# A change to a kernel

A Trainium2 kernel in raw Bass for eight cores. Each change is traced through the code before it is run; then its result is given, and at the end why.

## The inputs

From the reference program:

~~~python
D_MODEL = 1024
BATCH = 8
SEQ = 2048
DEPTH = 2
DEC_BATCH = 128
DEC_SEQ = 8
PAST_LEN = 16384
PAGE_SIZE = 128
SSD_HEAD_DIM = 64
SSD_INNER = D_MODEL
SSD_HEADS = SSD_INNER // SSD_HEAD_DIM
SSD_GROUPS = 4
SSD_STATE = 128
SSD_CONV = 4
SSD_CHUNK = 128
D_XBC = SSD_INNER + 2 * SSD_GROUPS * SSD_STATE
D_SC = D_MODEL
SC_CONV = 3
D_FF = 2816
N_MOD = 9
EPS = 1e-6
D_PROJ = SSD_INNER + D_XBC + SSD_HEADS + 3 * D_SC + 2 * D_MODEL
kernel_name = "hybrid_ssd_shortconv_adaln_decoder_step"
def setup_inputs(seed: int = 0) -> dict:
    key = jax.random.key(seed)
    ks = iter(jax.random.split(key, 40))
    nrm = lambda shape, s: jax.random.normal(next(ks), shape, jnp.float32) * s
    gain = lambda shape: 1.0 + nrm(shape, 0.02)
    dt0 = jnp.exp(jax.random.uniform(next(ks), (DEPTH, SSD_HEADS), jnp.float32,
                                     np.log(1e-3), np.log(1e-1)))
    a0 = jax.random.uniform(next(ks), (DEPTH, SSD_HEADS), jnp.float32, 1.0, 16.0)
    return {
        "x_prompt": nrm((BATCH, SEQ, D_MODEL), 1.0),
        "x_sample": nrm((DEC_BATCH, DEC_SEQ, D_MODEL), 1.0),
        "c_prompt": nrm((BATCH, D_MODEL), 1.0),
        "c_sample": nrm((DEC_BATCH, D_MODEL), 1.0),
        "state_ssm": nrm((DEPTH, DEC_BATCH, SSD_HEADS, SSD_HEAD_DIM, SSD_STATE), 0.3),
        "state_conv_ssd": nrm((DEPTH, DEC_BATCH, SSD_CONV - 1, D_XBC), 1.0),
        "state_conv_short": nrm((DEPTH, DEC_BATCH, SC_CONV - 1, D_SC), 1.0),
        "w_ada": nrm((DEPTH, D_MODEL, N_MOD * D_MODEL), 0.5 * D_MODEL ** -0.5),
        "b_ada": nrm((DEPTH, N_MOD * D_MODEL), 0.02),
        "norm_ffn1": gain((DEPTH, D_MODEL)),
        "norm_mix": gain((DEPTH, D_MODEL)),
        "norm_ffn2": gain((DEPTH, D_MODEL)),
        "ffn1_w_gu": nrm((DEPTH, D_MODEL, 2 * D_FF), D_MODEL ** -0.5),
        "ffn1_w_down": nrm((DEPTH, D_FF, D_MODEL), D_FF ** -0.5),
        "ffn2_w_gu": nrm((DEPTH, D_MODEL, 2 * D_FF), D_MODEL ** -0.5),
        "ffn2_w_down": nrm((DEPTH, D_FF, D_MODEL), D_FF ** -0.5),
        "w_in": nrm((DEPTH, D_MODEL, D_PROJ), D_MODEL ** -0.5),
        "ssd_conv_w": nrm((DEPTH, SSD_CONV, D_XBC), SSD_CONV ** -0.5),
        "ssd_conv_b": nrm((DEPTH, D_XBC), 0.02),
        "ssd_dt_bias": dt0 + jnp.log(-jnp.expm1(-dt0)),
        "ssd_a_log": jnp.log(a0),
        "ssd_d": gain((DEPTH, SSD_HEADS)),
        "ssd_norm": gain((DEPTH, SSD_INNER)),
        "w_out_ssd": nrm((DEPTH, SSD_INNER, D_MODEL), SSD_INNER ** -0.5),
        "sc_conv_w": nrm((DEPTH, SC_CONV, D_SC), SC_CONV ** -0.5),
        "w_out_sc": nrm((DEPTH, D_SC, D_MODEL), D_SC ** -0.5),
        "w_o": nrm((DEPTH, D_MODEL, D_MODEL), D_MODEL ** -0.5),
        "norm_final": gain((D_MODEL,)),
    }
~~~

## The kernel

This version passes the check below. Parts that the changes do not touch are left out, as marked.

~~~python
import numpy as np
from contextlib import ExitStack
import concourse.bass as bass
import concourse.mybir as mybir
from concourse.bass_utils import run_bass_kernel_spmd
F32 = mybir.dt.float32
BF16 = mybir.dt.bfloat16
AF = mybir.ActivationFunctionType
ALU = mybir.AluOpType
NCORES = 8
D = 1024
DFF = 2816
NJ = DFF // 128
LP = 2048
NS = 16
# ... lines 16 to 19 left out
WB = 256
NSLOT = 5
# ... lines 22 to 24 left out
B_OSSD, B_OSC, B_WO, NMIXB = NWIN, NWIN + 4, NWIN + 8, NWIN + 12
SMP = 4
NT = [512, 512, 512, 512, 128]
# ... lines 28 to 53 left out
    def then_inc(self, sig, *names, by=1):
        sig.count += by
        for n in names:
            if self.eng.e is None:
                assert n not in sig.at, n
                sig.at[n] = sig.count
            else:
                assert sig.at[n] == sig.count, n
        if self.ins is not None:
            self.ins.then_inc(sig.h, by)
class Eng:
# ... lines 65 to 67 left out
    def wait_ge(self, sig, name):
        if self.e is None:
            return
        v = sig.count if name is PREV else sig.at[name]
        if v > self.seen.get(sig, 0):
            self.seen[sig] = v
            self.e.wait_ge(sig.h, v)
    def matmul(self, out, lhsT, rhs, start, stop):
        return Ins(self, self.e and self.e.matmul(out, lhsT=lhsT, rhs=rhs, start=start, stop=stop))
# ... lines 77 to 94 left out
    def dma(self, out, in_):
        return Ins(self, self.e and self.e.dma_start(out=out, in_=in_))
class Arena:
# ... lines 98 to 102 left out
    def alloc(self, name, shape, dtype, at=None):
# ... lines 104 to 106 left out
        if at is None:
            at = (self.off + 63) // 64 * 64
            self.off = at + size
        assert at % 32 == 0 and at + size <= self.end, (name, at + size)
# ... lines 111 to 116 stand in the diff
    def __init__(self):
        self.ring = []
# ... lines 119 to 128 left out
    def ffn(self, l, which, tiles, lead, late, mods):
# ... lines 130 to 132 left out
        while jb < NBLK:
            n = lead if jb == 0 and lead else 1
# ... lines 135 to 141 stand in the diff
                self.npair += 1
            if mods and n == 1:
                items.append(self.mod(*mods.pop(0)))
            jb += n
        order = [(m, si) for m in range(8 - late) for si in range(len(tiles))]
        order += [(m, si) for si in range(len(tiles)) for m in range(8 - late, 8)]
# ... lines 148 to 159 left out
    def mixer(self, l, nmods):
        table, n = {}, 0
        for k in range(4):
# ... lines 163 to 166 left out
            base += [("wo", m) for m in range(8)]
            blocks, uses = {}, {}
            for s, (kind, m) in enumerate(base):
                out = []
# ... lines 171 to 177 stand in the diff
                blk = first[kind] // WB + m // 2 if kind in first else {"osc": B_OSC, "ossd": B_OSSD, "wo": B_WO}[kind] + m // 2
                if m % 2 == 0 and kind not in ("gsc", "osc", "gssd", "ossd"):
                    blocks[kind] = self.block("mix", l, blk)
                elif m % 2 == 0 and kind in ("gsc", "gssd"):
                    blocks[kind] = self.block("mix", l, blk)
# ... lines 183 to 195 left out
            for blk, (kk, s, nn) in uses.items():
                if blk is not None:
                    table[kk, s] = [t + (True,) if t[0] == nn else t for t in table[kk, s]]
# ... lines 199 to 205 stand in the diff
    at, pace = (SMP_CHUNK_AT, 1.0) if c == SMP else CHUNK_AT[c]
    return at + int(r * pace + 0.5)
def chunks_at(k, s):
    return [(c, r) for c in list(range(4)) + ([SMP] if k == 0 else []) for r in range(16) if step_slot(c, r) == s]
def seqs_at(k, s):
    return [(b, s - t) for b, t in SEQ_AT[k] if 0 <= s - t < 6]
CAST_GRP = ((C_XBC // WB, 8), (C_Z // WB, 4), (C_SCB // WB, 12), (C_GSC // WB, 4), (B_OSC, 4), (C_GSSD // WB, 4), (B_OSSD, 4), (B_WO, 4))
def cast_grp(b):
    for g, (lo, n) in enumerate(CAST_GRP):
# ... lines 215 to 218 left out
def build_program():
# ... lines 220 to 223 left out
        return nc.dram_tensor(name, list(shape), F32, kind="ExternalInput").ap()
    def dout(name, shape):
        return nc.dram_tensor(name, list(shape), F32, kind="ExternalOutput").ap()
    def dscr(name, shape, dt):
        return nc.dram_tensor(name, list(shape), dt, kind="Internal").ap()
# ... lines 229 to 234 left out
    s0A_in = din("s0A_in", [2, NS, 1024, 128])
# ... lines 236 to 256 left out
    ssm_s_out = dout("ssm_s_out", [2, NS, 1024, 128])
# ... lines 258 to 265 left out
    def pb(b, n=512, off=0):
        return psum[:, b * 512 + off:b * 512 + off + n]
# ... lines 268 to 282 left out
    ones_b = A.alloc("ones_b", [128, 128], BF16)
# ... lines 284 to 296 left out
    n_sq = A.alloc("n_sq", [128, 512], BF16)
    h_tmp = A.alloc("h_tmp", [128, 256], F32)
    n_tmp = [A.alloc(f"n_tmp{i}", [128, 512], F32) for i in range(2)]
    n_rstd = A.alloc("n_rstd", [128, 512], F32)
    PQ = (A.off + 63) // 64 * 64
    REG = {}
    for ri, r in enumerate("PQ"):
        b0 = PQ + 18432 * ri
        REG[r] = [A.alloc(f"{r}0", [128, 8, 512], BF16, at=b0), A.alloc(f"{r}1", [128, 8, 512], BF16, at=b0 + 8192),
                  A.alloc(f"{r}S", [128, 8, 128], BF16, at=b0 + 16384)]
# ... lines 307 to 341 left out
    EXT = []
    for l in range(2):
        b0 = XB + (32768 if l == 0 else 0)
        EXT.append(dict(m1=A.alloc(f"m1_{l}", [128, 8, 512], BF16, at=b0),
# ... lines 346 to 350 left out
                        s0A=[A.alloc(f"s0A{i}_{l}", [128, 8, 128], F32, at=b0 + at) for i, at in enumerate((20480, 24576, 16384))],
# ... lines 352 to 363 left out
    pe_done, act_done, dve_done, pool_done = (sem(n) for n in ("pe_done", "act_done", "dve_done", "pool_done"))
    tab_in, cst_in, wdt_in = sem("tab_in"), sem("cst_in"), sem("wdt_in")
    x_in = [sem(f"x_in{k}") for k in range(5)]
    x_st = [sem(f"x_st{k}") for k in range(4)]
# ... lines 368 to 375 left out
    s0A_ld = [sem(f"s0A_ld{i}") for i in range(3)]
    s0T_ld = [sem(f"s0T_ld{i}") for i in range(3)]
    s0A_st = [sem(f"s0A_st{i}") for i in range(3)]
# ... lines 379 to 383 left out
    FF, MX, NG = {}, {}, {}
    FF[0, 0, 0] = plan.ffn(0, 0, SA, 2, 0, left)
    FF[0, 0, 1] = plan.ffn(0, 0, SB2, 0, 3, [])
    MX[0], NG[0] = plan.mixer(0, list(range(24, 32)))
# ... lines 388 to 392 left out
    MX[1], NG[1] = plan.mixer(1, [])
# ... lines 394 to 400 left out
    def grp_index(l, k, kind, m, q):
        for s in range(88):
            for n, kd, mm_, qq, blk, frees in MX[l][k, s]:
                if (kd, mm_, qq) == (kind, m, q):
                    return n
    def rb_index(l, k, c, half):
        at = 8 * k + 2 * c + half if c != SMP else 8 + half
# ... lines 408 to 417 stand in the diff
            table.setdefault(lo + t * (hi - lo) // n, []).append((jobs[t // 21], t % 21))
    def put(J, slots, table):
        for r, s in enumerate(slots):
            table.setdefault(s, []).append((J, r))
    last = None
    for l in range(2):
# ... lines 424 to 436 stand in the diff
        lay([j0, j1], 14 if l == 0 else 2, 84, t)
        t = JOBS[l, 0, 1] = {}
        jS = job(l, 1, SMP, "f1", l, RP, 2, 6, ("nm", (l, 0, 1), 7))
        lay([jS], 4, 40, t)
        j0 = job(l, 1, 0, "f1", l, RP, 0, 6, ("h", (l, 1, SMP), 7))
        put(j0, [46, 48, 50, 52, 54, 55, 56, 57, 57, 57, 58, 58] + [58] * 4 + [59] * 5, t)
        for k in range(4):
# ... lines 444 to 449 left out
            if k == 3:
                t.clear()
                put(J, [64, 64, 65, 65, 66, 66, 67, 67, 68, 68, 69, 70] + [71, 71, 72, 72, 73, 74, 75, 76, 77], t)
                j3 = job(l, 2, 3, "mx", l, RQ, 1, 6, ("nm", (l, 2, 2), 7))
# ... lines 454 to 457 left out
        jS = job(l, 2, SMP, "mx", l, RQ, 2, 6, ("nm", (l, 2, 3), 7))
# ... lines 459 to 463 left out
        if l == 0:
# ... lines 465 to 467 left out
            last = ("h", (1, 0, SMP), 7)
# ... lines 469 to 476 left out
    def x_wait(e, J, kc):
        l, i, k, st, sl = J["l"], J["i"], J["k"], J["st"], J["sl"]
# ... lines 479 to 486 left out
        elif k in (0, 1):
# ... lines 488 to 498 left out
    def slot_wait(pe, idx):
        if ring[idx][0] == "mix":
            pe.wait_ge(w_copy[idx % NSLOT], ("ld", idx))
        else:
            pe.wait_ge(w_cast[idx % NSLOT], ("ld", idx))
    def free_by(kind, q):
        if kind in ("dt", "z", "c", "gsc", "gssd") or (kind == "xbc" and q == SMP):
            return act_done
        return dve_done
    CHAIN = [(0, c) for c in range(4)] + [(0, SMP)] + [(k, c) for k in range(1, 4) for c in range(4)]
    def chunk(l, k, c):
        RP, RQ = regs(l)
        samp = c == SMP
        cols = slice(0, 128) if samp else slice(128 * c, 128 * c + 128)
        xcA, xcB, X = REG[RQ][0], REG[RQ][1], EXT[l]
        def src(m):
            if samp:
                return X["xbcs"][:, m, :]
            return (xcA[:, m, cols] if m < 8 else xcB[:, m - 8, cols])
        pq = c % 2 if not samp else 0
        tk = tok_s if samp else tok[:, c]
        def cp(g):
            if samp:
                return Cp_s[:, 4 * g:4 * g + 4, :]
            return Cp[g // 2][:, 4 * (g % 2):4 * (g % 2) + 4, :]
        i = CHAIN.index((k, c))
        before = (l,) + CHAIN[i - 1] if i else None
        two = [j for j in CHAIN[:i] if (j[1] % 2 if j[1] != SMP else 0) == pq]
        return dict(id=(l, k, c), l=l, k=k, samp=samp, cols=cols, src=src, xdt=xdt[pq], tok=tk, B=Btok_s if samp else Btok,
                    xd=xdtd_s if samp else xdtd, cp=cp, state=not samp and (k, c) != (0, 0), before=before, xfree=(l,) + two[-1] if two else None,
                    stb=(l,) + [j for j in CHAIN[:i] if j[1] != SMP][-1] if i else None,
                    Rb=[Rb[rb_index(l, k, c, h) % 3] for h in range(2)], rb=[rb_index(l, k, c, h) for h in range(2)],
                    sz=REG[RP][1], last=(not samp and c == 3))
# ... lines 532 to 537 left out
        for it in items:
# ... lines 539 to 546 left out
        return next(it for it in FF[l, which, g] if it[0] == "pair")[5]
    def wv(blk):
        return wview[blk % NSLOT]
# ... lines 550 to 574 left out
    LASTG, free_of = {}, {}
# ... lines 576 to 590 left out
    def before_in_bank4(c, what):
        order = sorted([(step_slot(i, 0), 0, i, "T") for i in range(4)] + [(step_slot(i, 13), 1, i, "gn") for i in range(4)])
# ... lines 593 to 595 left out
    cb4 = pb(6).rearrange("p (g f) -> p g f", g=4)
# ... lines 597 to 602 left out
    def pe_program(pe):
        def norm(J, r):
            if r == 10:
                l, i, k = J["id"]
                if J["bank"] == 5:
# ... lines 608 to 615 stand in the diff
                pe.wait_ge(act_done, ("scT",))
            if midx >= 6:
                pe.wait_ge(dve_done, ("modevac", midx - (6 if midx < 8 else 1)))
            for cc in range(2):
                for kc in range(8):
                    i = pe.matmul(pb(mod_bank(midx), 17, 17 * cc), wv(blk)[:, kc, 128 * cc:128 * cc + 128], scT[:, kc, :], kc == 0, kc == 7)
            i.then_inc(pe_done, ("modmm", midx), ("rel", blk))
        def ffn(l, which, g):
            tiles, i, seen = tiles_of(g), 2 * which, set()
            reg = regs(l)[0 if which == g else 1]
# ... lines 626 to 630 left out
            for s, it in in_order(FF[l, which, g]):
# ... lines 632 to 635 left out
                elif it[0] == "pair":
# ... lines 637 to 646 left out
                    for kc in range(8):
                        h_wait(pe, l, i, k, kc)
                        mm = pe.matmul(pb(p % 2, nt), wv(bg)[:, kc, 128 * jj:128 * jj + 128], H[:, kc, :], kc == 0, kc == 7)
# ... lines 650 to 653 left out
                    for kc in range(8):
                        mm = pe.matmul(pb(2 + p % 2, nt), wv(bu)[:, kc, 128 * jj:128 * jj + 128], H[:, kc, :], kc == 0, kc == 7)
                    mm.then_inc(pe_done, ("up", p), *([("rel", bu)] if done else []), *([("hdone", l, which, k)] if pend[si] == p else []))
                else:
                    _, m, si, w, d, done = it
                    k, nt = tiles[si], NT[tiles[si]]
                    pe.wait_ge(wd_in[w % 3], ("wd", w))
                    if d >= 2:
                        pe.wait_ge(dve_done, ("res", d - 2))
                    for j in range(NJ):
# ... lines 664 to 669 stand in the diff
            q = SMP if samp else k
            if r == 0:
                if C["before"] is not None:
                    pe.wait_ge(dve_done, ("xdtd", C["before"]))
                if samp or c == 0:
                    if C["stb"] is not None:
                        pe.wait_ge(dve_done, ("yn", C["stb"]))
                    pe.wait_ge(dve_done, ("tok", l, q))
                else:
                    what, i = before_in_bank4(c, "T")
# ... lines 680 to 691 stand in the diff
                if C["stb"] is not None:
                    pe.wait_ge(dve_done, ("supd", C["stb"], 1))
                pe.wait_ge(dve_done, ("tok", l, q))
                Mt = pb16(5, 512).rearrange("p (g f) -> p g f", g=4)
# ... lines 696 to 709 stand in the diff
                pe.wait_ge(dve_done, ("xdtd", cid))
                if half:
                    pe.wait_ge(dve_done, ("supd", cid, 0))
                for gg in range(2):
                    g = 2 * half + gg
                    i = pe.matmul(pb(5, 256, 256 * gg), C["B"][:, g, :], C["xd"][:, 4 * g:4 * g + 4, :].rearrange("p a b -> p (a b)"), True, True)
# ... lines 716 to 757 left out
        def seq(l, k, b, r):
            if r == 1:
                pe.wait_ge(s0T_ld[b % 3], ("s0T", l, b))
                pe.wait_ge(dve_done, ("evac", (l, 0, SMP), 1) if k == 0 else ("yn", (l, k, 3)))
                if b > 0:
                    pe.wait_ge(dve_done, ("ys", l, b - 1))
                t = s0T_of(l, b)
                for h in range(16):
                    pe.wait_ge(pool_done, ("cp", (l, 0, SMP), h // 4))
                    i = pe.matmul(yo8[64 * (h % 2):64 * (h % 2) + 64, h // 2, :], t[:, 64 * h:64 * h + 64], Cp_s[:, h, 8 * b:8 * b + 8], True, True)
                i.then_inc(pe_done, ("yo", l, b))
                pe.wait_ge(act_done, ("Bm", l, b))
                for half in range(2):
                    if b > 0:
                        pe.wait_ge(dve_done, ("sadd", l, b - 1, half))
                    for j in range(4 * half, 4 * half + 4):
                        i = pe.matmul(snp4[half][:, j % 4, :], xdtd_s[:, 2 * j:2 * j + 2, :].rearrange("p a b -> p (a b)"), EXT[l]["Bm"][:, j // 2, :], True, True)
                    i.then_inc(pe_done, ("snp", l, b, half))
        def group(l, k, n, kind, m, q, blk, frees):
            RP, RQ = regs(l)
            X, nt, ps = EXT[l], NT[q], psum[:, n % 4 * 512:n % 4 * 512 + NT[q]]
            if n >= 4:
                pe.wait_ge(free_of[l, n - 4], ("free", l, n - 4))
            if blk is not None:
                slot_wait(pe, blk)
            if kind == "mod":
                for cc in range(2):
                    for kc in range(8):
                        i = pe.matmul(pb(n % 4, 17, 17 * cc), wv(blk)[:, kc, 128 * cc:128 * cc + 128], scT[:, kc, :], kc == 0, kc == 7)
            elif kind == "dt":
                pe.wait_ge(wdt_in, ("wdt",))
                H = REG[RP][2] if q == SMP else REG[RP][0]
                for kc in range(8):
                    h_wait(pe, l, 1, q, kc)
                    i = pe.matmul(pbp(n % 4, 16, nt), wdt[:, l, 16 * kc:16 * kc + 16], H[:, kc, :], kc == 0, kc == 7)
            elif kind == "osc":
                H = X["vTs"] if q == SMP else X["vT"]
                for kc in range(8):
                    pe.wait_ge(dve_done, ("v", l, q, kc))
                    i = pe.matmul(ps, wv(blk)[:, kc, 128 * (m % 2):128 * (m % 2) + 128], H[:, kc, :], kc == 0, kc == 7)
            elif kind == "ossd":
                H = REG[RQ][2] if q == SMP else REG[RP][1]
                pe.wait_ge(dve_done, ("sfin", l) if q == SMP else ("yn", (l, k, 3)))
                for kc in range(8):
                    i = pe.matmul(ps, wv(blk)[:, kc, 128 * (m % 2):128 * (m % 2) + 128], H[:, kc, :], kc == 0, kc == 7)
            elif kind == "wo":
                H = X["m1s"] if q == SMP else X["m1"]
                for kc in range(8):
                    pe.wait_ge(pool_done, ("m1", l, q, kc))
                    i = pe.matmul(ps, wv(blk)[:, kc, 128 * (m % 2):128 * (m % 2) + 128], H[:, kc, :], kc == 0, kc == 7)
            else:
                H = REG[RP][2] if q == SMP else REG[RP][0]
                for kc in range(8):
                    i = pe.matmul(ps, wv(blk)[:, kc, 128 * (m % 2):128 * (m % 2) + 128], H[:, kc, :], kc == 0, kc == 7)
            names = [("grp", l, n)]
            if frees:
                names.append(("rel", blk))
# ... lines 815 to 820 stand in the diff
                    for J, r in JOBS["mix", l, k].get(s, []):
                        norm(J, r)
                    for c, r in chunks_at(k, s):
# ... lines 824 to 831 stand in the diff
                        pe.wait_ge(dve_done, ("ys", l, NS - 1))
                        for g in range(4):
                            for a in range(2):
# ... lines 835 to 841 stand in the diff
                norm(JOBS["first"], 10)
        for l in range(2):
# ... lines 844 to 849 left out
    def act_program(act):
        def norm(J, r):
            l, i, k = J["id"]
            nt, x = NT[k], xt(J["st"], J["sl"], k)
            if r < 8:
                x_wait(act, J, r)
                if r < 3 and J["after"] is not None:
# ... lines 857 to 865 stand in the diff
                act.act(J["rstd"][:, 0:nt], pb(J["bank"], nt), AF.Ln, bias=EPS).then_inc(act_done, ("ln", J["id"]))
                act.wait_ge(act_done, ("ln", J["id"]))
                act.act(J["rstd"][:, 0:nt], J["rstd"][:, 0:nt], AF.Exp, scale=-0.5).then_inc(act_done, ("rstd", J["id"]))
# ... lines 869 to 899 left out
        def scan(C, r):
            cid, l = C["id"], C["l"]
            samp, c, k = C["samp"], C["id"][2], C["k"]
# ... lines 903 to 936 left out
        def mixer(l):
            RP, RQ = regs(l)
            X = EXT[l]
# ... lines 940 to 1109 left out
        J = JOBS["end"]
        norm(J, 7)
        final_scale(7)
        norm(J, 11)
    def dve_program(dve):
# ... lines 1115 to 1121 stand in the diff
                dve.wait_ge(dve_done, PREV)
                dve.tt(out[:, 0:nt], rstd[:, 0:nt], tmp[kc % 2][:, 0:nt], ALU.add).then_inc(dve_done, ("sum", J["id"], kc))
            elif 12 <= r < 20 and l < 2:
# ... lines 1125 to 1132 stand in the diff
                    dve.wait_ge(act_done, ("h", J["id"], kc - 2))
                dve.tt(tmp[kc % 2][:, 0:nt], x[:, kc, :], rstd[:, 0:nt], ALU.mult).then_inc(dve_done, ("nm", J["id"], kc))
            if 13 <= r and l < 2 and k == SMP:
                kc = r - 13
                t = seq3(tmp[kc % 2][:, 0:nt])
# ... lines 1138 to 1184 left out
        def ffn(l, which, g):
            tiles, i, seen = tiles_of(g), 2 * which, set()
            for s, it in in_order(FF[l, which, g]):
                for J, r in hooks(JOBS[l, which, g], s, seen):
                    norm(J, r)
                if it[0] == "mod":
                    _, ml, cb, blk, midx = it
# ... lines 1192 to 1204 left out
                    resid(l, i, "f1" if which == 0 else "f2", tiles[si], m, pb(4 + d % 2, NT[tiles[si]]), ("res", d))
# ... lines 1206 to 1210 left out
        def scan(C, r):
# ... lines 1212 to 1214 left out
            if r == 1:
                T = pb16(4).rearrange("p (h f) -> p h f", h=16)
# ... lines 1217 to 1270 left out
        def seq(l, k, b, r):
            if r not in (2, 3):
                return
            sA = EXT[l]["s0A"][b % 3]
            half = r - 2
            if half == 0:
                sl = slice(8 * b, 8 * b + 8)
                dve.wait_ge(pe_done, ("yo", l, b))
                dve.wait_ge(dve_done, ("evac", (l, 0, SMP), 1))
                dve.tt(ySacc[:, :, sl], ySacc[:, :, sl], yo8, ALU.add).then_inc(dve_done, ("ys", l, b))
            dve.wait_ge(cd_in, ("cd", l))
            dve.wait_ge(cd_in2, ("cd", l))
            dve.wait_ge(s0A_ld[b % 3], ("s0A", l, b))
            dve.wait_ge(pe_done, ("snp", l, b, half))
            for j in range(4 * half, 4 * half + 4):
                i = dve.stt(sA[:, j, :], sA[:, j, :], cdA[:, j, b:b + 1], snp4[half][:, j % 4, :], ALU.mult, ALU.add)
                i.then_inc(dve_done, *([("sadd", l, b, half)] if j % 4 == 3 else []))
        def mixer(l):
            RP, RQ = regs(l)
            X = EXT[l]
# ... lines 1291 to 1393 left out
            def carry_s(k):
                w = [vecsT[:, :, V_SCW(l, kk):V_SCW(l, kk) + 1] for kk in range(2)]
                tmp = h_tmp[:, 48:56].unsqueeze(2)
# ... lines 1397 to 1435 left out
            for k in range(4):
                tl = [SMP, 0] if k == 0 else [k]
                for s in range(89):
# ... lines 1439 to 1446 left out
                    if k == 3 and s == 0:
                        dve.wait_ge(dve_done, ("ys", l, NS - 1))
                        dve.wait_ge(act_done, ("z", l, SMP, 7))
                        dve.tt(ySacc[:], ySacc[:], REG[RQ][2][:], ALU.mult).then_inc(dve_done, ("ysz", l))
# ... lines 1451 to 1453 left out
                    if s == 8:
                        for q in tl:
# ... lines 1456 to 1462 stand in the diff
                        dve.cast(tok[:], pb(5, 320).rearrange("p (c a b) -> p c a b", c=4, a=5)[:, :, 0:5:2, :]).then_inc(dve_done, ("tok", l, k))
                        if k == 0:
                            dve.cast(tok_s[:], pb(5, 80, 320).rearrange("p (a b) -> p a b", a=5)[:, 0:5:2, :]).then_inc(dve_done, ("tok", l, SMP))
# ... lines 1466 to 1474 left out
        J = JOBS["first"]
        for r in range(9):
            norm(J, r)
        for it in mods0:
            _, ml, cb, blk, midx = it
# ... lines 1480 to 1489 left out
        J = JOBS["end"]
# ... lines 1491 to 1493 left out
        kind = what[0]
# ... lines 1495 to 1503 left out
    def pool_program(pool):
        def load(idx):
            if idx < len(ring) and ring[idx][0] != "mix":
                if idx >= NSLOT:
                    pool.wait_ge(pe_done, ("rel", idx - NSLOT))
                pool.dma(wslot[idx % NSLOT][:], weights(ring[idx])).then_inc(w_cast[idx % NSLOT], ("ld", idx), by=16)
# ... lines 1510 to 1513 left out
        def cast_block(l, b):
            if b < NWIN:
                src = w_in[l, b]
            elif b < B_OSC:
                src = w_out_ssd[l, b - B_OSSD]
            elif b < B_WO:
                src = w_out_sc[l, b - B_OSC]
            else:
                src = w_o[l, b - B_WO]
            g = cast_grp(b)
            lastb = CAST_GRP[g][0] + CAST_GRP[g][1] - 1
            pool.dma(wscr[l, b], src).then_inc(scr_cast[l][g], *([("cast", l, g)] if b == lastb else []), by=16)
        def ffn(l, which, g):
# ... lines 1527 to 1533 stand in the diff
                    downs.setdefault(it[1], it[3])
            nlead = 2 * len(tiles_of(g)) * (NBLK - 2)
            for s, it in in_order(items):
                if s > at:
                    at = s
                    for _ in range(pace[s]):
# ... lines 1540 to 1548 left out
                    if which == 0 and g == 1 and s == 40:
                        X = EXT[l]
# ... lines 1551 to 1562 left out
        def load_rb(l, idx):
            r = idx - 34 * l
            k, at = (0, r) if r < 10 else ((r - 2) // 8, (r - 2) % 8)
            samp = r in (8, 9)
            half = at % 2
            src = ascr_s[8 * half:8 * half + 8, :] if samp else ascr[k % 2, at // 2, 8 * half:8 * half + 8, :]
            pool.wait_ge(as_out if samp else a_out, ("ascr", l, SMP if samp else k))
            pool.dma(Rb[idx % 3][:].rearrange("p a b -> p (a b)"), src.rearrange("h l -> (h l)").partition_broadcast(128)).then_inc(rb_in[idx % 3], ("rb", idx), by=16)
        def next_rb(C, half):
            l, k, idx = C["l"], C["k"], C["rb"][half] + 3
# ... lines 1573 to 1586 left out
        def cp(C, g):
# ... lines 1588 to 1603 left out
        def scan(C, r):
# ... lines 1605 to 1609 left out
            elif r == 4:
                cp(C, 0)
                cp(C, 1)
# ... lines 1613 to 1615 left out
            elif r == 6:
                cp(C, 2)
# ... lines 1618 to 1629 stand in the diff
            pool.dma(s0T_of(l, b), s0T_in[l, b]).then_inc(s0T_ld[b % 3], ("s0T", l, b), by=16)
# ... lines 1631 to 1641 stand in the diff
            late = list(late_casts) if l == 0 else []
# ... lines 1643 to 1649 stand in the diff
                        for q in tl:
                            pool.wait_ge(dve_done, ("p2", l, q))
                            if q == SMP:
                                pool.dma(ascr_s, acumT_s).then_inc(as_out, ("ascr", l, q), by=16)
                            else:
                                pool.dma(ascr[k % 2].rearrange("c h l -> h c l"), acumT.rearrange("h (c l) -> h c l", c=4)).then_inc(a_out, ("ascr", l, k), by=16)
                    if s == 18:
                        if k > 0:
                            pool.wait_ge(pool_done, PREV)
                            pool.wait_ge(act_done, ("ea", (l, k - 1, 3), 1))
                            pool.wait_ge(act_done, ("ea", (l, 0, SMP), 1))
                        for idx in bfirst(l, k):
                            load_rb(l, idx)
# ... lines 1663 to 1681 stand in the diff
                            load_s0T(l, b)
                    for b, r in seqs_at(k, s):
                        seq(l, k, b, r)
                    for n, kind, m, q, blk, frees in MX[l].get((k, s), []):
# ... lines 1686 to 1699 left out
        def x_first(k):
            pool.dma(xt("f1", 0, k), xsrc[:, :, T0[k]:T0[k] + NT[k]]).then_inc(x_in[k], ("xin", k), by=16)
        for idx in range(NSLOT):
            if idx == 3:
# ... lines 1704 to 1713 stand in the diff
                    ffn(l, which, g)
                if which == 0:
                    mixer(l)
        for kc in (3, 6):
            pool.wait_ge(act_done, ("fs", kc))
            pool.wait_ge(act_done, ("rstd", (2, 0, 1)))
            x = xap("f2", 1, 1, kc)
            pool.tt(x, x, end_rstd[:], ALU.mult).then_inc(pool_done, ("nm", (2, 0, 1), kc))
    def sp_program(sp):
        xsrc = xT_in.rearrange("(kc p) t -> p kc t", p=128)
        ysrc = yT_out.rearrange("(kc p) t -> p kc t", p=128)
        def load(idx):
            if idx < len(ring) and ring[idx][0] == "mix":
                sp.wait_ge(pe_done, ("rel", idx - NSLOT))
                _, l, b = ring[idx]
                sp.wait_ge(scr_cast[l][cast_grp(b)], ("cast", l, cast_grp(b)))
                sp.dma(wslot[idx % NSLOT][:], wscr[l, b]).then_inc(w_copy[idx % NSLOT], ("ld", idx), by=16)
        def x_first(k):
            sp.dma(xt("f1", 0, k), xsrc[:, :, T0[k]:T0[k] + NT[k]]).then_inc(x_in[k], ("xin", k), by=16)
        def store_x(l, k, st):
            sp.wait_ge(dve_done, ("x", st, l, k, 7))
            sp.dma(xscr[k], xt(st, l, k)).then_inc(x_st[k], ("xst", l, k), by=16)
        def load_x(l, k, st):
            sp.dma(xt(st, l, k), xscr[k]).then_inc(x_ld[k], ("xld", l, k), by=16)
        def final(k):
            sp.wait_ge(dve_done, ("nm", (2, 0, k), 7))
# ... lines 1740 to 1748 stand in the diff
                    sp.wait_ge(pe_done, ("grp", l, NG[l] - 1))
                    for i in range(3):
                        sp.wait_ge(s0A_st[i], ("sst", l, 15 - (15 - i) % 3))
                    sp.wait_ge(o_csss, ("csss", l))
                    for k in (0, 1):
                        sp.wait_ge(x_st[k], ("xst", l, k))
                        load_x(l, k, "f2")
                if (l, which, g) == (1, 1, 1) and it[0] == "down" and it[1] in (1, 3, 4) and it[2] == 0:
# ... lines 1757 to 1766 stand in the diff
                        sp.wait_ge(x_st[k - 1], ("xst", l, k - 1))
                        sp.wait_ge(x_st[k + 1], ("xst", l, k + 1))
                        load_x(l, k + 1, "mx")
                    if k == 0 and s == 26:
                        sp.wait_ge(pool_done, ("csxu", l, 15))
                        sp.dma(csx_s_out[l], X["csx"][:]).then_inc(o_csxs, ("csxs", l), by=16)
# ... lines 1773 to 1775 left out
                    if k == 3 and s == 52:
                        sp.wait_ge(act_done, ("cssu", l, 7))
                        sp.dma(css_s_out[l], X["css"][:]).then_inc(o_csss, ("csss", l), by=16)
                        sp.wait_ge(act_done, ("hs", l, 3, 7))
                        sp.dma(css_p_out[l], hist_s[:]).then_inc(o_cssp, ("cssp", l), by=16)
# ... lines 1781 to 1787 stand in the diff
            sp.dma(dst[:], src).then_inc(tab_in, *([("tab",)] if i == 2 else []), by=16)
        for i, (dst, src) in enumerate(((consts, consts_in), (xbcv, xbcv_in), (dtb, dtb_in), (a_col, alog_in))):
            sp.dma(dst[:], src).then_inc(cst_in, *([("cst",)] if i == 3 else []), by=16)
# ... lines 1791 to 1797 left out
        for part in range(4):
            for kc in (2 * part, 2 * part + 1):
                sp.wait_ge(pool_done if kc in (3, 6) else dve_done, ("nm", (2, 0, 1), kc))
            sl = slice(2 * part, 2 * part + 2)
# ... lines 1802 to 1887 left out
        st = np.asarray(inp["state_ssm"][:, NS * i:NS * (i + 1)]).reshape(2, NS, 1024, 128)
# ... lines 1889 to 1914 left out
~~~

## The check

Each version is built for the chip and then run in the instruction-level simulator with its race detector on. The run must end, and the outputs must be finite and agree with the reference within bounds. A version can fail by a data race, a semaphore race, a deadlock, NaN or inf, wrong values, a read of memory that it has not written, or a refusal by the build. The simulator fills memory that was never written with NaN and refuses most reads of bytes that still belong to an earlier tile.

## Change 1, to the kernel above

~~~diff
--- before.py
+++ after.py
@@ -111,6 +111,7 @@
         self.n += 1
         return self.nc.alloc_sbuf_tensor_at(f"{name}_{self.n}", list(shape), dtype, offset=at)
 SA, SB2 = (2, 3, SMP), (0, 1)
+MOD_AT = (50, 58, 66, 74)
 NBLK = DFF // WB
 NBT = D // WB
 class Plan:
@@ -135,7 +136,7 @@
             b = [(self.block("g", l, which, jb + q), self.block("u", l, which, jb + q)) for q in range(n)]
             order = [(q, jj, si) for q in range(n) for jj in range(2) for si in range(len(tiles))]
             if n > 1:
-                order.sort(key=lambda o: o[2])
+                order.sort(key=lambda o: o[2] if l or which else (0, 2, 1)[o[2]])
             for i, (q, jj, si) in enumerate(order):
                 done = not any(o[0] == q for o in order[i + 1:])
                 items.append(("pair", 2 * (jb + q) + jj, si, jj, b[q], self.npair, done))
@@ -171,7 +172,7 @@
                 smp = (k == 0 and s < 24) or (k == 3 and s >= 24)
                 if s == 0:
                     out += [("dt", 0, q, None) for q in ([SMP, 0] if k == 0 else [k])]
-                if l == 0 and k < 2 and s >= 80 and s % 2 == 0 and nmods:
+                if l == 0 and k < 2 and s in MOD_AT and nmods:
                     cb = nmods.pop(0)
                     out.append(("mod", cb, k, self.block("ada", l, cb)))
                 first = {"xbc": C_XBC, "z": C_Z, "c": C_SCC, "h": C_SCH, "b": C_SCB, "gsc": C_GSC, "gssd": C_GSSD}
@@ -199,7 +200,7 @@
         return {key: [t if len(t) == 6 else t + (False,) for t in v] for key, v in table.items()}, n
 def spread(n, slots):
     return [(i + 1) * n // slots - i * n // slots for i in range(slots)]
-CHUNK_AT = ((24, 1.25), (34, 1.2), (44, 1.0), (52, 0.9))
+CHUNK_AT = ((24, 1.25), (34, 1.2), (45, 1.0), (54, 0.75))
 SMP_CHUNK_AT = 66
 SEQ_AT = {0: [(0, 77), (1, 80), (2, 83)], 1: [(3 + i, 66 + 3 * i) for i in range(7)], 2: [(10 + i, 67 + 3 * i) for i in range(6)], 3: []}
 def step_slot(c, r):
@@ -408,10 +409,12 @@
         return 34 * l + at + (2 if k > 0 else 0)
     def regs(l):
         return ("P", "Q") if l == 0 else ("Q", "P")
-    def job(l, i, k, st, sl, reg, idx, bank, after):
+    def job(l, i, k, st, sl, reg, idx, bank, after, each=False):
         sq, tmp, rstd = (end_sq, end_tmp, end_rstd) if bank == 7 else (n_sq, n_tmp, n_rstd)
-        return dict(id=(l, i, k), l=l, i=i, k=k, st=st, sl=sl, dst=REG[reg][idx], bank=bank, after=after, sq=sq, tmp=tmp, rstd=rstd)
+        return dict(id=(l, i, k), l=l, i=i, k=k, st=st, sl=sl, dst=REG[reg][idx], bank=bank, after=after, sq=sq, tmp=tmp, rstd=rstd, each=each)
     JOBS = {}
+    sq_each = [v for t in (n_tmp[0], n_tmp[1], n_rstd) for v in (t[:].bitcast(BF16)[:, 0:512], t[:].bitcast(BF16)[:, 512:1024])]
+    sq_each += [n_sq[:], h_tmp[:].bitcast(BF16)]
     def lay(jobs, lo, hi, table):
         n = 21 * len(jobs)
         for t in range(n):
@@ -424,13 +427,13 @@
         RP, RQ = regs(l)
         t = JOBS[l, 0, 0] = {}
         if l == 0:
-            j2 = job(0, 0, 2, "f1", 0, RP, 0, 6, None)
-            j3 = job(0, 0, 3, "f1", 0, RP, 1, 6, ("nm", (0, 0, 2), 7))
-            jS = job(0, 0, SMP, "f1", 0, RP, 2, 6, ("nm", (0, 0, 3), 7))
+            j2 = job(0, 0, 2, "f1", 0, RP, 0, 6, None, True)
+            jS = job(0, 0, SMP, "f1", 0, RP, 2, 6, ("nm", (0, 0, 2), 7), True)
+            j3 = job(0, 0, 3, "f1", 0, RP, 1, 6, ("h", (0, 0, SMP), 7), True)
             JOBS["first"] = j2
-            put(j3, [0] * 6 + [1] * 6 + [2] * 5 + [3] * 4, t)
-            put(jS, [4] * 7 + [5] * 4 + [6] * 4 + [7] * 6, t)
-            last = ("h", (0, 0, SMP), 7)
+            put(jS, [0] * 9 + [1] * 5 + [2] * 7, t)
+            put(j3, [3] * 10 + [6] * 1 + [7] * 10, t)
+            last = ("nm", (0, 0, 3), 7)
         xs = ("f1", 0) if l == 0 else ("f2", 0)
         j0 = job(l, 0, 0, *xs, RQ, 0, 6, last)
         j1 = job(l, 0, 1, *xs, RQ, 1, 6, ("nm", (l, 0, 0), 7))
@@ -608,8 +611,15 @@
                     pe.wait_ge(act_done, ("Btok", (l, 0, SMP) if (i, k) == (1, 1) else (l, k - 1 if i == 1 else 3, 3)))
                 if J["bank"] == 7:
                     pe.wait_ge(dve_done, ("evac", (1, 3, 3), 1))
-                pe.wait_ge(dve_done, ("sum", J["id"], 7))
-                pe.matmul(pb(J["bank"], NT[k]), ones_b[:], J["sq"][:, 0:NT[k]], True, True).then_inc(pe_done, ("stat", J["id"]))
+                if J["each"]:
+                    pe.wait_ge(dve_done, ("ones",))
+                    for kc in range(8):
+                        pe.wait_ge(act_done, ("sq", J["id"], kc))
+                        mm = pe.matmul(pb(J["bank"], NT[k]), ones_b[:], sq_each[kc][:, 0:NT[k]], kc == 0, kc == 7)
+                    mm.then_inc(pe_done, ("stat", J["id"]))
+                else:
+                    pe.wait_ge(dve_done, ("sum", J["id"], 7))
+                    pe.matmul(pb(J["bank"], NT[k]), ones_b[:], J["sq"][:, 0:NT[k]], True, True).then_inc(pe_done, ("stat", J["id"]))
         def mod(l, cb, blk, midx):
             slot_wait(pe, blk)
             if midx == 0:
@@ -664,6 +674,17 @@
                         pe.wait_ge(dve_done, ("hj", l, which, k, j))
                         mm = pe.matmul(pb(4 + d % 2, nt), wdq[w % 3][:, j, :], hid[si][:, j, :], j == 0, j == NJ - 1)
                     mm.then_inc(pe_done, ("down", d), *([("wdrel", w)] if done else []))
+        def cb(C):
+            l, k, src = C["l"], C["k"], C["src"]
+            if C["before"] is not None:
+                pe.wait_ge(dve_done, ("mt", C["before"], 3))
+            if C["id"][2] == 0 and k > 0:
+                pe.wait_ge(dve_done, ("sadd", l, SEQ_AT[k - 1][-1][0], 1))
+            for m in range(8, 16):
+                pe.wait_ge(act_done, ("xc", l, SMP if C["samp"] else k, m))
+            for g in range(4):
+                i = pe.matmul(cb4[:, g, :], src(8 + g), src(12 + g), True, True)
+            i.then_inc(pe_done, ("CB", C["id"]))
         def scan(C, r):
             cid, l, k, src = C["id"], C["l"], C["k"], C["src"]
             samp, c = C["samp"], C["id"][2]
@@ -680,12 +701,14 @@
                     pe.wait_ge(dve_done, ("yn" if what == "gn" else "xdtd", (l, k, i)))
                 if c == 0 and k > 0:
                     pe.wait_ge(dve_done, ("sfin", l) if k == 3 else ("ys", l, SEQ_AT[k - 1][-1][0]))
-                for m in range(16):
+                for m in range(8):
                     pe.wait_ge(act_done, ("xc", l, q, m))
                 T = pb16(4).rearrange("p (m f) -> p m f", m=8)
                 for m in range(8):
                     i = pe.transpose(T[:, m, :], src(m), ident_b[:])
                 i.then_inc(pe_done, ("T", cid))
+            elif r == 1 and c != 0:
+                cb(C)
             elif r == 3:
                 if C["before"] is not None:
                     pe.wait_ge(act_done, ("Btok", C["before"]))
@@ -696,14 +719,6 @@
                 for g in range(4):
                     i = pe.transpose(Mt[:, g, :], src(8 + g), ident_b[:])
                 i.then_inc(pe_done, ("Mt", cid))
-            elif r == 1:
-                if C["before"] is not None:
-                    pe.wait_ge(dve_done, ("mt", C["before"], 3))
-                if c == 0 and k > 0:
-                    pe.wait_ge(dve_done, ("sadd", l, SEQ_AT[k - 1][-1][0], 1))
-                for g in range(4):
-                    i = pe.matmul(cb4[:, g, :], src(8 + g), src(12 + g), True, True)
-                i.then_inc(pe_done, ("CB", cid))
             elif r in (5, 8) and not samp:
                 half = r // 8
                 pe.wait_ge(act_done, ("Btok", cid))
@@ -815,6 +830,18 @@
             if kind in OKIND and LASTG[l, kind, q] == n:
                 names.append((OKIND[kind], l, q) if kind != "gssd" else ("hdone", l, "mx", q))
             i.then_inc(pe_done, *names)
+        def first_wo(l, k, n, ends):
+            blk, frees = ends
+            for b in range(2):
+                pe.wait_ge(free_of[l, n + b - 4], ("free", l, n + b - 4))
+            slot_wait(pe, blk)
+            for lo, hi in ((0, 6), (6, 8)):
+                for b in range(2):
+                    for kc in range(lo, hi):
+                        pe.wait_ge(pool_done, ("m1", l, k, kc))
+                        i = pe.matmul(pb((n + b) % 4), wv(blk)[:, kc, 128 * b:128 * b + 128], EXT[l]["m1"][:, kc, :], kc == 0, kc == 7)
+                    if hi == 8:
+                        i.then_inc(pe_done, ("grp", l, n + b), *([("rel", blk)] if b and frees else []))
         def mixer(l):
             for k in range(4):
                 for s in range(89):
@@ -824,8 +851,10 @@
                         scan(chunk(l, k, c), r)
                     for b, r in seqs_at(k, s):
                         seq(l, k, b, r)
-                    if s == 10:
+                    if s == 15:
                         tok_rows(l, k)
+                    if s == 26:
+                        cb(chunk(l, k, 0))
                     if k == 3 and s == 2:
                         pe.wait_ge(act_done, ("ssq", l))
                         pe.wait_ge(dve_done, ("yn", (l, 2, 3)))
@@ -835,7 +864,11 @@
                                 i = pe.matmul(gn4[:, g, :], ones_b[:], y_sq[:, 2 * g + a, :], a == 0, a == 1)
                         i.then_inc(pe_done, ("sgn", l))
                     for n, kind, m, q, blk, frees in MX[l].get((k, s), []):
-                        group(l, k, n, kind, m, q, blk, frees)
+                        if kind == "wo" and m < 2 and k < 3:
+                            if m == 0:
+                                first_wo(l, k, n, (blk, MX[l][k, s + 1][-1][5]))
+                        else:
+                            group(l, k, n, kind, m, q, blk, frees)
         for i, it in enumerate(mods0):
             mod(*it[1:])
             if i == 5:
@@ -857,9 +890,9 @@
                     act.wait_ge(dve_done, J["after"])
                     if J["after"][0] == "nm" and J["after"][1][0] < 2:
                         act.wait_ge(act_done, ("h", J["after"][1], 7))
-                if r >= 3:
+                if r >= 3 and not J["each"]:
                     act.wait_ge(dve_done, ("sum", J["id"], r - 2))
-                o = J["rstd"] if r == 0 else J["tmp"][r % 2]
+                o = sq_each[r] if J["each"] else J["rstd"] if r == 0 else J["tmp"][r % 2]
                 act.act(o[:, 0:nt], x[:, r, :], AF.Square).then_inc(act_done, ("sq", J["id"], r))
             elif r == 11:
                 act.wait_ge(pe_done, ("stat", J["id"]))
@@ -1115,7 +1148,7 @@
         def norm(J, r):
             l, i, k = J["id"]
             nt, x, tmp, rstd = NT[k], xt(J["st"], J["sl"], k), J["tmp"], J["rstd"]
-            if 2 <= r <= 8:
+            if 2 <= r <= 8 and not J["each"]:
                 kc = r - 1
                 out = rstd if kc < 7 else J["sq"]
                 dve.wait_ge(act_done, ("sq", J["id"], kc))
@@ -1125,8 +1158,10 @@
                 kc = r - 12
                 x_wait(dve, J, kc)
                 dve.wait_ge(act_done, ("rstd", J["id"]))
-                if kc < 2:
+                if kc < 2 and not J["each"]:
                     dve.wait_ge(dve_done, ("sum", J["id"], 7))
+                elif kc < 2:
+                    dve.wait_ge(pe_done, ("stat", J["id"]))
                 elif k == SMP:
                     dve.wait_ge(dve_done, ("h", J["id"], kc - 2))
                 else:
@@ -1456,7 +1491,7 @@
                             n_ = dendT_s if q == SMP else dendT
                             dve.wait_ge(act_done, ("dend", l, q) if q == SMP else ("dend", l, q, 3))
                             dve.tt(n_, n_, dt64(q), ALU.mult).then_inc(dve_done, ("p5", l, q))
-                    if s == 11:
+                    if s == 16:
                         dve.wait_ge(pe_done, ("tokT", l, k))
                         if k > 0:
                             dve.wait_ge(pool_done, ("seg", (l, k - 1, 3), 3))
@@ -1527,7 +1562,8 @@
             items = FF[l, which, g]
             n = sum(it[0] != "mod" for it in items)
             todo = list(casts.get((l, which, g), []))
-            pace = spread(len(todo), n)
+            hold = 14 if (l, which, g) == (0, 0, 0) else 0
+            pace = [0] * hold + spread(len(todo), n - hold)
             downs, prev, at = {}, None, -1
             for it in items:
                 if it[0] == "down":
@@ -1618,12 +1654,6 @@
                 cp(C, 3)
                 sdec(C, 1)
                 next_rb(C, 1)
-        def load_s0A(l, b):
-            if b >= 3:
-                pool.wait_ge(s0A_st[b % 3], ("sst", l, b - 3))
-            elif l > 0:
-                pool.wait_ge(s0A_st[b % 3], ("sst", 0, 15 - (15 - b) % 3))
-            pool.dma(EXT[l]["s0A"][b % 3][:], s0A_in[l, b].rearrange("(j p) n -> p j n", p=128)).then_inc(s0A_ld[b % 3], ("s0A", l, b), by=16)
         def load_s0T(l, b):
             if b >= 3:
                 pool.wait_ge(pe_done, ("yo", l, b - 3))
@@ -1631,11 +1661,6 @@
         def seq(l, k, b, r):
             if r == 2 and (b + 3) in [x for x, _ in SEQ_AT[k]]:
                 load_s0T(l, b + 3)
-            if r == 3 and 1 <= b and b + 2 < NS:
-                load_s0A(l, b + 2)
-            if r == 4:
-                pool.wait_ge(dve_done, ("sadd", l, b, 1))
-                pool.dma(ssm_s_out[l, b].rearrange("(j p) n -> p j n", p=128), EXT[l]["s0A"][b % 3][:]).then_inc(s0A_st[b % 3], ("sst", l, b), by=16)
         def mixer(l):
             RP, RQ = regs(l)
             X = EXT[l]
@@ -1643,7 +1668,7 @@
             for k in range(4):
                 tl = [SMP, 0] if k == 0 else [k]
                 for s in range(89):
-                    if k == 0 and late and s >= 8 and s % 4 == 0:
+                    if k == 0 and late and s % 3 == 2:
                         pool.wait_ge(pe_done, ("grp", l, MX[l][0, s - 1][-1][0]))
                         cast_block(*late.pop(0))
                     if s == 7:
@@ -1663,19 +1688,13 @@
                     if k == 0 and s == 24:
                         pool.wait_ge(act_done, ("etot", l))
                         pool.dma(escr, etot[:]).then_inc(e_out, ("etot", l), by=16)
-                    if k == 0 and s == 30:
-                        load_s0A(l, 0)
-                        load_s0A(l, 1)
+                    if k == 0 and s == 50:
                         pool.wait_ge(e_out, ("etot", l))
                         for half in range(2):
                             src = escr.rearrange("(j two) b -> two j b", two=2)[half].unsqueeze(0).to_broadcast([64, 8, 16])
                             pool.dma(cdA[64 * half:64 * half + 64, :, :], src).then_inc((cd_in, cd_in2)[half], ("cd", l), by=16)
                     for c, r in chunks_at(k, s):
                         scan(chunk(l, k, c), r)
-                    if k == 0 and s == 76:
-                        pool.wait_ge(pe_done, ("Y", (l, 0, SMP), 1))
-                        pool.wait_ge(pool_done, ("cp", (l, 0, SMP), 3))
-                        load_s0A(l, 2)
                     if k < 3 and s == (74 if k == 0 else 62):
                         pool.wait_ge(dve_done, ("mt", (l, 0, SMP) if k == 0 else (l, k, 3), 3))
                         for b, _ in SEQ_AT[k][:3]:
@@ -1704,10 +1723,11 @@
                 x_first(2)
             load(idx)
         for i, it in enumerate(mods0):
+            load(it[3] + NSLOT)
             if i == 4:
+                x_first(SMP)
+            if i == 6:
                 x_first(3)
-                x_first(SMP)
-            load(it[3] + NSLOT)
         for l in range(2):
             for which in range(2):
                 for g in range(2):
@@ -1740,9 +1760,10 @@
             sp.dma(ysrc[:, :, T0[k]:T0[k] + NT[k]], xt("f2", 1, k)).then_inc(o_y[k], ("y", k), by=16)
         def ffn(l, which, g):
             for s, it in in_order(FF[l, which, g]):
-                if (l, which, g) == (0, 0, 0) and it[0] == "pair" and s in (6, 10):
+                if (l, which, g) == (0, 0, 0) and it[0] == "pair" and s == 3:
                     sp.wait_ge(pe_done, ("gate", it[5]))
-                    x_first(0 if s == 6 else 1)
+                    x_first(0)
+                    x_first(1)
                 if which == 0 and g == 1 and s in (2, 10):
                     store_x(l, 2 if s == 2 else 3, "f1")
                 if which == 1 and g == 0 and s == 1:
@@ -1757,10 +1778,33 @@
                     final({1: 2, 3: 3, 4: SMP}[it[1]])
                 for b in freed(it):
                     load(b + NSLOT)
+        def load_s0A(l, b):
+            if b >= 3:
+                sp.wait_ge(s0A_st[b % 3], ("sst", l, b - 3))
+            elif l > 0:
+                sp.wait_ge(s0A_st[b % 3], ("sst", 0, 15 - (15 - b) % 3))
+            sp.dma(EXT[l]["s0A"][b % 3][:], s0A_in[l, b].rearrange("(j p) n -> p j n", p=128)).then_inc(s0A_ld[b % 3], ("s0A", l, b), by=16)
+        def seq(l, b, r):
+            if r == 4:
+                sp.wait_ge(dve_done, ("sadd", l, b, 1))
+                sp.dma(ssm_s_out[l, b].rearrange("(j p) n -> p j n", p=128), EXT[l]["s0A"][b % 3][:]).then_inc(s0A_st[b % 3], ("sst", l, b), by=16)
+            if r == 3 and 1 <= b and b + 2 < NS:
+                load_s0A(l, b + 2)
         def mixer(l):
             X = EXT[l]
             for k in range(4):
-                for s in range(88):
+                for s in range(89):
+                    if k == 0 and s == 56:
+                        for i in (2, 3):
+                            sp.wait_ge(x_st[i], ("xst", l, i))
+                        load_s0A(l, 0)
+                        load_s0A(l, 1)
+                    if k == 0 and s == 76:
+                        sp.wait_ge(pe_done, ("Y", (l, 0, SMP), 1))
+                        sp.wait_ge(pool_done, ("cp", (l, 0, SMP), 3))
+                        load_s0A(l, 2)
+                    for b, r in seqs_at(k, s):
+                        seq(l, b, r)
                     if k in (1, 2) and s == 3:
                         store_x(l, k - 1, "mx")
                     if k in (1, 2) and s == 12:
@@ -1781,7 +1825,7 @@
                     if k == 3 and s == 66:
                         sp.wait_ge(dve_done, ("supd", (l, 3, 3), 1))
                         sp.dma(ssm_p_out[l], sT[:]).then_inc(o_ssmp, ("ssmp", l), by=16)
-                    for n, kind, m, q, blk, frees in MX[l][k, s]:
+                    for n, kind, m, q, blk, frees in MX[l].get((k, s), []):
                         if frees:
                             load(blk + NSLOT)
         for i, (dst, src) in enumerate(((cT, cT_in), (badaT, badaT_in), (vecsT, vecsT_in))):
~~~

### Trace

1. The hunks, in diff order.
 - `MOD_AT = (50, 58, 66, 74)` moves the mixer "mod" groups from s = 80, 82, 84, 86.
 - The `order.sort` key puts the sample tile before tile 3 in `FF[0, 0, 0]`.
 - `CHUNK_AT` changes for chunks 2 and 3.
 - `job` gains `each`. `sq_each` gives eight bf16 views over `n_tmp`, `n_rstd`, `n_sq`, `h_tmp`.
 - The first three norms become j2, jS, j3 with new slots.
 - PE: eight accumulating stat matmuls; `cb` split out of `scan`; `first_wo`; `tok_rows` at 15.
 - ACT and DVE: `each` branches; the token cast moves to 16.
 - Pool: `hold`, late casts at `s % 3 == 2`, cdA at 50, x loads reordered.
 - SP: x loads at s = 3; all s0A traffic; 89 steps.

2. Order of `FF[0,0,0]`. The lead is 2, so there are 2*2*3 = 12 pairs: items 0-3 are tile 2, 4-7 SMP, 8-11 tile 3. The slots `[0]*9+[1]*5+[2]*7` and `[3]*10+[6]*1+[7]*10` both total 21. jS ends at slot 2, before item 4; j3 ends at slot 7, before item 8. `done` is recomputed from the sorted list, so releases follow the new order.

3. Do the eight square buffers get overwritten too early? For j2, ACT writes `sq_each[0..7]` and PE waits `("sq", J["id"], kc)` for each. `n_rstd` holds squares 4 and 5, and Ln writes it only after `act.wait_ge(pe_done, ("stat", J["id"]))`. DVE writes `tmp[0]` and `tmp[1]` at kc = 0, 1, each after `dve.wait_ge(pe_done, ("stat", J["id"]))`. jS squares wait `("nm", (0,0,2), 7)` and, as that is an "nm", also ACT's h 7 of j2. That releases `n_rstd` and both `n_tmp`.

4. j3 follows `("h", (0,0,SMP), 7)`. The condition on "nm" skips the ACT wait, but SMP h is a DVE product: `dve.wait_ge(dve_done, ("h", J["id"], kc - 2))`. Its count covers DVE's reads. The next ordinary job waits `last = ("nm", (0,0,3), 7)` plus ACT's h 7. DVE's first write of `n_sq` there comes after its own wait on j3's stat, so PE's reads are closed.

5. Legality: [128,512] F32 as bf16 is [128,1024], two halves of 512; `h_tmp` 256 F32 gives 512. Square to bf16 in SBUF is a plain ACTIVATE. The stat is one accumulation group in one bank with start only at kc = 0, the accumulation chain the Trainium skill's PSUM page prescribes. The writer of `("ones",)` and another user of `h_tmp` stand in omitted lines.

6. Could x loads deadlock? Pool does `load(it[3] + NSLOT)` then `x_first(SMP)` at i = 4 and `x_first(3)` at i = 6. The PE text treats midx below 8 as the early set, which agrees with 8 mods (shift and scale, 2048 columns / 256), so i = 6 exists. The load waits a release from mod 6, needing only earlier evacuations and j2's stat, whose x is already queued. SP's item 3 is a pair, so x 0 and 1 are issued.

7. Mods at 50, 58, 66, 74: four per k, k < 2, eight as before. The bank is `n % 4`, guarded by `free_of[l, n - 4]`, and the slot by its own wait. Both 17-column halves complete in turn inside one group. The plan renumbers n everywhere. DVE's evacuation of "mod" is omitted.

8. `first_wo` at s = 80: no mod remains in 80-87, so the entry at 81 is n+1. It waits frees n-4 and n-3, belonging to earlier steps. It interleaves kc 0-5 on two different banks, then 6-7, increments `("grp", l, n)` before `n + b`, and takes `rel` from the m = 1 entry. k = 3 keeps the old path because SMP shares those steps. No input of m = 1 arrives later than those of m = 0, as both need all eight m1 pieces.

9. `CB`: for chunk 0, r = 0 is at 24, r = 1 at 25, r = 2 at 27, r = 3 at 28; `cb` at 26 falls before Mt at 28. T now waits m 0-7 and reads only m 0-7. Mt reads `src(8 + g)`, m 8-11; `cb` earlier on the same PE stream waited all of 8-15. For c = 1, 2, 3 and SMP, `r == 1 and c != 0` covers them. The removed branch's waits `("mt", before, 3)` and `("sadd", ..., 1)` are both in `cb`. Pool's `cp` reads C rows under omitted waits.

10. `CHUNK_AT`: T at 24, 34, 45, 54; gn (r = 13) at 40, 50, 58, 64. The order T0 T1 gn0 T2 gn1 T3 gn2 gn3 is the old one (44, 52 and 57 before). Chunk 1 ends at 52 before T3 at 54; chunk 0 ends at 43 before T2 at 45; chunk 3 ends at 65 before SMP at 66 and the k = 1 `seq` matmul at 67.

11. Token rows: PE at 15, DVE cast at 16, T needs tok at 24. Bank-5 norm stats belong to the previous k (the one printed, k = 3, starts at 64), and this k's normalised input already depends on them.

12. s0A on SP. Loads 0 and 1 at s = 56 wait x_st 2 and 3. That is the removed pool ordering replaced explicitly: for l = 0 the offsets 32768+20480 and +24576 fall in the x area. The third buffer at 16384 keeps waits on `("Y", (l,0,SMP), 1)` and now names `("cp", ..., 3)`.

13. Rotation: b = 0 stores at 77+4 = 81; b = 1 at r 3 = 83 loads 3 after sst 0. b = 2 loads 4 at 86, b = 1 stored at 84. b = 9 stores at 84+4 = 88, inside `range(89)`. b = 13 loads 15 at 79; b = 15 stores at 86. Every store waits `("sadd", l, b, 1)`; every reload waits the full store count, as the skill's DMA page requires. Each buffer has its own load and store semaphore, so no two DMAs share one in flight.

14. Can SP stall PE in a cycle? SP's waits on other engines at step s name DVE, ACT, PE or Pool work of step s or earlier (sadd at t+3 waited at t+4). The weight ring runs five blocks ahead. The `.get` at k, 88 avoids the missing key.

15. Late casts: steps 2, 5, ..., 86 give 29 places against 21, starting earlier, each after the PE group of s-1. `pace` has n entries. cdA is written at 50 and first read at 79, behind `cd_in` and `cd_in2`.

16. Weighing: no certain fault appears on printed lines. The riskiest new access is s0A written by SP over the old x and sample bytes; `sp.wait_ge(x_st[i], ("xst", l, i))` and the Y and cp waits close it. The remaining doubt lies in omitted users of `h_tmp` and omitted `cp` waits. The forecast is that the version passes.

Verdict before the run: it passes the check (chance of passing: 80 in 100).

### Result

The version passed the check. It also gave the right result on a Trainium2 chip.

## Why change 1 passed

A near version failed with a data race:

~~~text
RaceCondition: Single-core race (core 0)
READ(ones_b_13_55) without proper synchronization with prior op WRITE(ones_b_13_55) which is DVE instruction #1, but this READ is only synchronized with DVE instructions through #0.
Prior Instruction I-30400 : DVE Memset out=[dt.bfloat16@ones_b_13_55_set:[[128, 128], [1, 128]]] mode=Const constant=14976  update:S[dve_done]++1
Current Instruction I-256 :  PE Matmult out=[dt.float32@psum_set+3072:[[4096, 128], [1, 512]]] in=[dt.bfloat16@n_tmp0_30_72_set:[[1024, 128], [1, 512]], dt.bfloat16@ones_b_13_55_set:[[128, 128], [1, 128]]] start_tensor_calc=True stop_tensor_calc=False tile_size=(128, 128) tile_position=(0, 0) 
~~~

From that version to this one:

~~~diff
--- before.py
+++ after.py
@@ -137,5 +137,5 @@
             order = [(q, jj, si) for q in range(n) for jj in range(2) for si in range(len(tiles))]
             if n > 1:
-                order.sort(key=lambda o: (0, 2, 1)[o[2]])
+                order.sort(key=lambda o: o[2] if l or which else (0, 2, 1)[o[2]])
             for i, (q, jj, si) in enumerate(order):
                 done = not any(o[0] == q for o in order[i + 1:])
@@ -613,4 +613,5 @@
                     pe.wait_ge(dve_done, ("evac", (1, 3, 3), 1))
                 if J["each"]:
+                    pe.wait_ge(dve_done, ("ones",))
                     for kc in range(8):
                         pe.wait_ge(act_done, ("sq", J["id"], kc))
~~~

The place where the near version broke was the constant operand of the new statistic. `ones_b` is written by a DVE memset and read by PE. Before the change PE waited `("sum", J["id"], 7)` on `dve_done` before the stat matmul. A count reached by that later DVE instruction covers the memset too, so the wait on the sums also protected `ones_b`, without naming it.

The `each` path has no DVE sums; its remaining per-piece waits, `("sq", J["id"], kc)`, are on `act_done` and, for j2, say nothing about DVE. The added `pe.wait_ge(dve_done, ("ones",))` restores the lost order.

The near version lacks that line; its other differing line, the sort key, gives the same order for `l = 0`, `which = 0` and plays no part here. Its message names the pair: DVE memset of `ones_b`, instruction #1, against I-256, a PE matmul reading `n_tmp0` and `ones_b`, synchronised with DVE only through #0. The output offset 3072 is bank 6 (6 × 512) and `start_tensor_calc=True` with a 512-column operand fits kc = 0 of j2, the first norm. The six mods before it need no DVE wait in the printed code: `("modevac", ...)` begins at midx 6.

The deciding point is from the code and message: none of the waits left before this matmul brings PE past DVE instruction #0. That engines run unsynchronised except through semaphores is the Trainium skill's architecture page. What the near version does on a chip is not shown.

The trace in hindsight. The forecast was right, but no step reached the place that mattered most. Step 5 came nearest: it named `("ones",)` only to say its writer is omitted, and did not list what left with the `("sum", J["id"], 7)` wait, namely the order against the DVE memset of `ones_b`. Step 16 chose s0A on SP as the riskiest access instead. One remark is false: step 12 says that the third s0A load "now names" the wait on `("cp", ..., 3)`, but the removed Pool lines already had `pool.wait_ge(pool_done, ("cp", (l, 0, SMP), 3))`; the change only moved that wait to SP. Steps 5, 9, 11 and 12 leaned on left-out lines: `h_tmp` users, Pool's `cp` waits, the bank-5 norms, and the earlier Pool ordering against the x stores, which the removed lines do not show. The pass settles those doubts for the simulator's run; the separate chip run gave the right result.

To carry over. When a wait on one engine is replaced by waits on another, list every operand of the waiting instruction that the old wait covered, constants set once at the start included, and find the line that orders each one now.
